# A change to a kernel

A Trainium2 kernel in Tile. Each change is traced through the code before it is run; then its result is given, and at the end why.

## The inputs

From the reference program:

~~~python
D_MODEL = 2048
BATCH = 1
SEQ = 256
DEPTH = 2
N_MIXERS = 2
N_MLA_LAYERS = (DEPTH + 1) // 2
N_SSM_LAYERS = DEPTH // 2
D_FF = 4 * D_MODEL
RMS_EPS = 1e-6
MLA_HEADS = 16
QK_NOPE_DIM = 128
QK_ROPE_DIM = 64
QK_HEAD_DIM = QK_NOPE_DIM + QK_ROPE_DIM
V_HEAD_DIM = 128
Q_LORA_RANK = 512
KV_LORA_RANK = 512
MLA_IN_DIM = Q_LORA_RANK + KV_LORA_RANK + QK_ROPE_DIM
ROPE_THETA = 10000.0
Q_BLOCK = 128
SSM_EXPAND = 2
SSM_D_INNER = SSM_EXPAND * D_MODEL
SSM_HEAD_DIM = 64
SSM_HEADS = SSM_D_INNER // SSM_HEAD_DIM
SSM_GROUPS = 8
SSM_HEADS_PER_GROUP = SSM_HEADS // SSM_GROUPS
SSM_STATE = 128
SSM_CONV_WIDTH = 4
SSM_CHUNK = 256
SSM_CONV_DIM = SSM_D_INNER + 2 * SSM_GROUPS * SSM_STATE
SSM_IN_DIM = SSM_D_INNER + SSM_CONV_DIM + SSM_HEADS
kernel_name = "hybrid_mla_mamba2_sqrelu_trunk"
~~~

The reference program's inputs, by name, type and shape:

~~~text
x: float32 [1, 256, 2048]
positions: int32 [1, 256]
mix_norm_g: float32 [2, 2048]
mlp_norm_g: float32 [2, 2048]
mlp_w_in: float32 [2, 2048, 8192]
mlp_w_out: float32 [2, 8192, 2048]
mla_w_in: float32 [1, 2048, 1088]
mla_q_norm_g: float32 [1, 512]
mla_w_uq: float32 [1, 512, 3072]
mla_kv_norm_g: float32 [1, 512]
mla_w_ukv: float32 [1, 512, 4096]
mla_qk_norm_q: float32 [1, 192]
mla_qk_norm_k: float32 [1, 192]
mla_w_o: float32 [1, 2048, 2048]
ssm_w_in: float32 [1, 2048, 10304]
ssm_conv_w: float32 [1, 4, 6144]
ssm_conv_b: float32 [1, 6144]
ssm_dt_bias: float32 [1, 64]
ssm_a_log: float32 [1, 64]
ssm_d: float32 [1, 64]
ssm_norm_g: float32 [1, 4096]
ssm_w_out: float32 [1, 4096, 2048]
~~~

## The kernel

This version passes the check below. Parts that the changes do not touch are left out, as marked.

~~~python
import math
from contextlib import ExitStack
import numpy as np
import concourse.bacc as bacc
import concourse.bass as bass
import concourse.tile as tile
from concourse import bass_utils, mybir
F32 = mybir.dt.float32
F32R = mybir.dt.float32r
I32 = mybir.dt.int32
AF = mybir.ActivationFunctionType
ALU = mybir.AluOpType
AX = mybir.AxisListType
PSUM = bass.MemoryType.PSUM
P = 128
S = 256
# ... lines 17 to 22 left out
GROUPS = 8
SCALE = HD ** -0.5
# ... lines 25 to 28 left out
def inv_two_pi_parts():
# ... lines 30 to 32 left out
    for _ in range(5):
# ... lines 34 to 36 left out
        parts.append(float(part))
# ... lines 38 to 45 left out
class Flow:
# ... lines 47 to 63 left out
    def halves(self, raw, n, step=None):
# ... lines 65 to 67 left out
        for o in range(0, n, step or n):
            v = slice(o, o + (step or n))
            self.last = nc.scalar.activation(h[:, v], raw[:, v], AF.Copy)
            nc.vector.tensor_tensor(lo[:, v], raw[:, v], h[:, v].bitcast(F32), ALU.subtract)
        return h, lo
    def narrow_halves(self, raw):
        nc = self.nc
        out = []
        for q, p in enumerate(("wh", "wl")):
# ... lines 77 to 79 left out
            nc.scalar.activation(v[:, :, 0], w, AF.Copy)
            nc.vector.tensor_tensor(v[:, :, 1], w, v[:, :, 0].bitcast(F32), ALU.subtract)
            out.append(t)
# ... lines 83 to 88 left out
    def next(self, key):
# ... lines 90 to 94 left out
        return u, self.split.pop(j)
# ... lines 96 to 106 left out
def classical(key, src, nk=4, n=512):
    def units(flow):
# ... lines 109 to 112 left out
        for k in range(0, nk, 2):
            ld = Load("raw", src[:, k * n:(k + 2) * n])
            first = key == ("ain", "q", 0)
            out.append(Unit(key, 2, n, [ld], lambda ld=ld, f=first: flow.halves(ld.tile, 2 * n, 512 if f else None)))
# ... lines 117 to 130 left out
        add = lambda out, a, b: nc.vector.tensor_tensor(st[out].tile, st[a].tile, st[b].tile, ALU.add)
# ... lines 132 to 156 left out
class Trunk:
    def __init__(self, tc, ctx, d, out):
        self.tc, self.nc, self.d, self.out = tc, tc.nc, d, out
        nc = self.nc
        pool = lambda name, bufs, **kw: ctx.enter_context(tc.tile_pool(name=name, bufs=bufs, **kw))
# ... lines 162 to 175 left out
    def name(self, s):
        self.uid += 1
        return f"{s}_{self.uid}"
    def later(self, n, fn):
        self.queue.append([n, fn])
# ... lines 181 to 208 left out
    def rsqrt(self, ssq, n, width, eps=EPS, scale=None):
# ... lines 210 to 214 left out
    def square_sum(self, src, acc, scale=1.0):
        n = src.shape[-1]
        junk = self.scratch()
        self.nc.scalar.activation(junk[:, :n], src, AF.Square, scale=scale, accum_out=acc)
    def split_out(self, h, lo, src):
        self.nc.scalar.activation(h, src, AF.Copy)
        self.nc.vector.tensor_tensor(lo, src, h.bitcast(F32), ALU.subtract)
    def transposes(self, src, h, lo, t, wide=True):
        sl = slice(t * P, (t + 1) * P)
# ... lines 224 to 229 left out
    def block(self, keys, lhs, n=512, accs=None, first=True, last=True):
        nc = self.nc
        if accs is None:
            accs = [self.acc_tile() for _ in range(2)]
# ... lines 234 to 266 left out
    def from_tiles(self, tiles, off=0):
        def lhs(kt, t):
            h, lo = tiles[(kt + off) // 4]
            sl = slice(t * P, (t + 1) * P)
# ... lines 271 to 281 left out
    def finalize(self, nb, accs, wide=True):
# ... lines 283 to 286 left out
        elif nb % 2 == 0:
            for t in range(2):
                self.nx[nb // 2, t] = [self.ktile(self.xtp).rearrange("p a b -> p (a b)").rearrange("p (k n) -> p k n", n=P)
                                       for _ in range(2)]
        for t in range(2):
# ... lines 292 to 296 left out
            nc.vector.tensor_tensor(x, accs[t], x, ALU.add)
            xg = self.scratch()
            nc.vector.tensor_tensor(xg, x, g, ALU.mult)
            self.square_sum(x, self.nx_ssq[:, t * 4 + nb:t * 4 + nb + 1])
            self.later(0, lambda h=h, lo=lo, xg=xg: self.transposed(xg, h, lo, wide))
    def boundary_end(self):
        self.xT = self.nx
        self.set_rstd(self.nx_ssq)
    def set_rstd(self, ssq):
        tot = self.stat(2)
        self.nc.vector.tensor_reduce(tot, ssq.rearrange("p (t n) -> p t n", t=2), AX.X, ALU.add)
        r = self.rsqrt(tot, 2, D)
        keep = self.rs_pool[self.phase % 2]
        self.phase += 1
        self.nc.gpsimd.tensor_copy(keep[:, 0:2], r)
        self.nc.gpsimd.tensor_scalar(keep[:, 2:4], r, 0.5, None, ALU.mult)
        self.rs = [keep[:, t:t + 1] for t in range(2)]
        self.rsh = [keep[:, 2 + t:3 + t] for t in range(2)]
    def add_residual(self, nb, accs):
        for t in range(2):
            x = self.x[t][nb]
            self.nc.vector.tensor_tensor(x, accs[t], x, ALU.add)
    def start(self, seq):
        nc, d = self.nc, self.d
        self.flow = Flow(nc, self.wp, seq, (6, 3))
        cst = self.c.tile([P, C_END], F32, name="cst")
        self.cst = cst
        self.ident = cst[:, C_ID:C_ID + P]
        self.mhalf = self.c.tile([P, 16], F32, name="mhalf")
        warm = self.s2.tile([P, 512], F32R, tag="s2", name="warm")
        nc.vector.memset(warm.bitcast(F32), 1.0)
        bank = self.sm.tile([P, 512], F32, tag="sm", name="warmed")
        for _ in range(WARM):
            nc.tensor.matmul(bank, warm[:, :P], warm, start=True, stop=True)
        nc.gpsimd.memset(self.mhalf, -0.5)
        nc.scalar.dma_start(cst[:, C_G0:C_GQ], d["cst"][:, C_G0:C_GQ])
        nc.scalar.activation(self.stat(1), self.mhalf[:, :1], AF.Copy)
        raws = [self.ktile(self.k4, F32) for _ in range(4)]
        parts = [(0, slice(k, k + 1)) for k in range(4)] + [(1, slice(0, 2)), (1, slice(2, 4)), (2, slice(0, 4)), (3, slice(0, 4))]
        def some_x():
            j, k = parts.pop(0)
            nc.sync.dma_start(raws[j][:, k], d["xT"][j][:, k])
        self.flow.load(2, ((0, 512), (512, 1024)), some_x)
        for u in range(3, 7):
            some_x()
            self.flow.load(u)
        self.pos = self.c.tile([P, 2], I32, name="pos")
        self.x = [[self.res.tile([P, 512], F32, name=f"x{t}{n}") for n in range(4)] for t in range(2)]
        self.rs_pool = [self.c.tile([P, 4], F32, name=f"rs{i}") for i in range(2)]
        self.phase = 0
        self.xT = [(self.ktile(self.xtp), self.ktile(self.xtp)) for _ in range(4)]
        def split_x(j, ks):
            h, lo = self.xT[j]
            for k in ks:
                g = cst[:, C_G0 + 4 * j + k:C_G0 + 4 * j + k + 1]
                if (j, k) == (0, 0):
                    nc.vector.tensor_scalar(h[:, k], raws[j][:, k], g, None, ALU.mult)
                else:
                    nc.scalar.activation(h[:, k], raws[j][:, k], AF.Copy, scale=g)
                nc.vector.scalar_tensor_tensor(lo[:, k], raws[j][:, k], g, h[:, k].bitcast(F32), ALU.mult, ALU.subtract)
        split_x(0, (0,))
        self.flow.convert(1)
        split_x(0, (1, 2))
        self.flow.convert(2)
        split_x(0, (3,))
        self.flow.load(7)
        nc.sync.dma_start(cst[:, :C_G0], d["cst"][:, :C_G0])
        nc.sync.dma_start(cst[:, C_GQ:], d["cst"][:, C_GQ:])
        nc.sync.dma_start(self.pos, d["pos"])
        split_x(1, range(4))
        ssq = self.stat(8)
        self.later(0, lambda: split_x(2, range(4)))
        self.later(1, lambda: split_x(3, range(4)))
        def stats(n):
            for t in range(2):
                nc.sync.dma_start(self.x[t][n], d["x"][t * P:(t + 1) * P, n * 512:(n + 1) * 512])
                self.square_sum(self.x[t][n], ssq[:, t * 4 + n:t * 4 + n + 1])
            if n == 3:
                self.set_rstd(ssq)
        for n, at in enumerate(X_AT):
# ... lines 377 to 383 stand in the diff
            self.mlp_body(mp, layer, gain)
    def combinations(self, mp, xa):
        nc = self.nc
        f, S = {}, {}
        def whole(i, t):
            pool = "rx" if len(f) < 3 else "ry"
            f[i, t] = self.flow.pools[pool].tile([P, 1024], F32, tag=pool, name=self.name("xf"))
            h, lo = (v.rearrange("p k n -> p (k n)").bitcast(F32) for v in xa[i, t])
            nc.vector.tensor_tensor(f[i, t], h, lo, ALU.add)
            return f[i, t]
        def put(name, src, pool):
            S[name] = [(self.ktile(self.xtp).rearrange("p a b -> p (a b)") if pool is None else
                        pool.tile([P, 1024], F32R, name=self.name("s" + name))).rearrange("p (k n) -> p k n", n=P)
                       for _ in range(2)]
            self.split_out(*[v.rearrange("p k n -> p (k n)") for v in S[name]], src)
        def less(out, a, b):
            nc.vector.tensor_tensor(out, a, b, ALU.subtract)
            return out
        def one():
            a21, a11 = whole(0, 1), whole(0, 0)
            a22 = whole(1, 1)
            less(a22, a21, a22)
            put("N5", a22, mp)
            f["s1"] = a22
        def two():
            put("N7", less(f[0, 1], f[0, 1], f[0, 0]), mp)
            put("N6", less(f[0, 0], f[0, 0], f["s1"]), mp)
            a12 = whole(1, 0)
            less(a12, a12, f[0, 0])
        def three():
            put("N3", f[1, 0], None)
        return S, (one, two, three)
    def mlp_body(self, mp, layer, gain):
        nc = self.nc
        xa, rs = self.xT, self.rs
        us = {}
        def hidden(r, pp, j, t):
            nc.scalar.activation(r, r, AF.Square)
            if (pp, j) not in us:
                us[pp, j] = (self.ktile(self.k4), self.ktile(self.k4))
            h, lo = us[pp, j]
            return lambda wide: self.transposes(r, h, lo, t, wide)
        def relu(src, t):
            r = self.scratch()
            nc.scalar.activation(r, src, AF.Relu, scale=rs[t])
            return r
        def lhs_x(kt, t):
            return [v[:, kt % 8] for v in xa[kt // 8, t]]
        def lhs_u(pp):
            return self.from_tiles([us[pp, 0], us[pp, 1]])
        S, steps = self.combinations(mp, xa)
        S["M1"], S["N4"], S["M2"] = xa[0, 0], xa[1, 1], xa[1, 0]
        out, bank, v, count = {}, {}, {}, {}
        due = []
        at = [0.0, 0.0]
        def when(us, fn):
            due.append((at[0] + us, fn))
        def move(us):
            at[0] += us
            for e in [e for e in due if e[0] <= at[0]]:
                due.remove(e)
                e[1]()
        def turn(r, p, j, t, us):
            fn = hidden(r, p, j, t)
            at[1] = max(at[0] + us, at[1] + TR_GAP)
            due.append((at[1], lambda: fn(False)))
        def pair_of_banks(pool):
            return [pool.tile([P, 512], F32, tag=pool.name, name=self.name(pool.name)) for _ in range(2)]
        def products(accs, key, lhs, kt, first, last):
            u, (h, lo) = self.flow.next(key)
            for q in range(2):
                k = 2 * kt + q
                wh, wl = h[:, q * 512:(q + 1) * 512], lo[:, q * 512:(q + 1) * 512]
                for t, b in enumerate(accs):
                    ah, al = lhs(k, t)
                    nc.tensor.matmul(b, ah, wh, start=first and q == 0, stop=False)
                    nc.tensor.matmul(b, ah, wl, start=False, stop=False)
                    nc.tensor.matmul(b, al, wh, start=False, stop=last and q == 1)
        sub = lambda o, a, b: nc.vector.tensor_tensor(o, a, b, ALU.subtract)
        plus = lambda o, a, b: nc.vector.tensor_tensor(o, a, b, ALU.add)
        def relu_in_place(r, t):
            nc.scalar.activation(r, r, AF.Relu, scale=rs[t])
            return r
        def after(name, p):
            if name == "M1":
                v["m1"] = self.scratch()
                nc.scalar.activation(v["m1"], bank["M1"], AF.Copy)
            elif name in ("N5", "N6"):
# ... lines 472 to 474 left out
                w, c, e = (self.scratch() for _ in range(3))
# ... lines 476 to 494 left out
        for tok in tokens:
            key = (tok[0], layer) + tok[1:]
            if tok[0] == "s":
                _, p, name, d = tok
# ... lines 499 to 505 left out
                products([bank[name]], key, lambda k, t: [x[:, k] for x in S[name]], d,
# ... lines 507 to 510 left out
            elif tok[0] == "c":
                _, p, j, o = tok
# ... lines 513 to 523 left out
            else:
                _, p, nb, o = tok
# ... lines 526 to 528 left out
                if o == 3:
                    self.add_residual(nb, out.pop(nb))
# ... lines 531 to 535 left out
        for nb in range(4):
            keys = [("mo", layer, 7, nb, q) for q in range(2)]
            if gain is None and nb == 3:
                self.last_block(keys, lhs_u(7))
                break
# ... lines 541 to 543 left out
            else:
                for t in range(2):
                    self.result(t, nb, slice(0, 512), accs[t])
# ... lines 547 to 552 left out
    def last_block(self, keys, lhs):
        units = [(wh, wl) for key in keys for nk, wh, wl, end in self.flow.piece(key)]
        for t, cols in ((0, slice(0, 512)), (1, slice(0, 256)), (1, slice(256, 512))):
# ... lines 556 to 563 left out
    def rope_tables(self, mp):
        nc = self.nc
        self.cc = mp.tile([P, 4, 64], F32, name="cc")
        self.ss = mp.tile([P, 4, 64], F32, name="ss")
        posf = self.stat(2)
        nc.vector.tensor_copy(posf, self.pos)
        ang = mp.tile([P, 2, 2, 32], F32, name="ang")
        inv = self.cst[:, C_INV:C_INV + 32]
        raw = mp.tile([P, 2, 32], F32, name="angr")
        for t in range(2):
            nc.vector.tensor_scalar(raw[:, t], inv, posf[:, t:t + 1], None, ALU.mult)
        hi = mp.tile([P, 2, 32], F32R, name="angh")
        nc.vector.tensor_copy(hi, raw)
        nc.vector.tensor_copy(ang[:, 0], hi.bitcast(F32))
        nc.vector.tensor_tensor(ang[:, 1], raw, hi.bitcast(F32), ALU.subtract)
        a2 = ang.rearrange("p a t f -> p (a t f)")
        tot = mp.tile([P, 128], F32, name="angs")
        pr = mp.tile([P, 128], F32, name="angp")
        rd = mp.tile([P, 128], F32, name="angq")
        def fraction(v, c=MAGIC):
            nc.vector.tensor_scalar(rd, v, c, c, ALU.add, ALU.subtract)
            nc.vector.tensor_tensor(v, v, rd, ALU.subtract)
# ... lines 586 to 598 left out
        nc.vector.tensor_scalar(rd[:, 0:64], f, MAGIC, MAGIC, ALU.add, ALU.subtract)
        nc.vector.tensor_tensor(f, f, rd[:, 0:64], ALU.subtract)
        nc.vector.tensor_scalar(f, f, 0.4999999, -0.4999999, ALU.min, ALU.max)
        self.later(3, lambda: self.rope_trig(mp, f, pr))
    def rope_trig(self, mp, f, pr):
# ... lines 604 to 606 left out
        with self.tc.issue_after(self.flow.last.ins):
            nc.scalar.activation(sn, f, AF.Sin, scale=2 * math.pi)
            nc.scalar.activation(cs, f, AF.Sin, scale=math.pi)
# ... lines 610 to 620 left out
    def rope(self, mp, x):
# ... lines 622 to 624 left out
        a = mp.tile([P, 4, 64], F32, tag="ropea", name=self.name("ra"), bufs=1).rearrange("p (t h) f -> p t h f", t=2)[:, :, 0:m]
        b = mp.tile([P, 4, 64], F32, tag="ropeb", name=self.name("rb"), bufs=1).rearrange("p (t h) f -> p t h f", t=2)[:, :, 0:m]
# ... lines 627 to 630 left out
    def latent(self, accs, gain, tiles):
        nc = self.nc
        ssq = self.stat(2)
        for t in range(2):
            self.square_sum(accs[t], ssq[:, t:t + 1], scale=self.rs[t])
# ... lines 636 to 640 left out
        for t in range(2):
            cn = self.scratch()
            nc.vector.scalar_tensor_tensor(cn, accs[t], r2[:, t:t + 1], g, ALU.mult, ALU.mult)
            fns.append(lambda t=t, cn=cn: self.transposes(cn, tiles[0], tiles[1], t))
        return fns
    def mla(self, gain):
        nc, d = self.nc, self.d
        with ExitStack() as ctx:
            mp = ctx.enter_context(self.tc.tile_pool(name="mla", bufs=1, reuse_waits="tile"))
            self.mla_body(mp, gain)
    def mla_body(self, mp, gain):
        nc, d = self.nc, self.d
        cq = [mp.tile([P, 4, 256], F32R, name=f"cq{i}") for i in range(2)]
        ckv = [mp.tile([P, 4, 256], F32R, name=f"ckv{i}") for i in range(2)]
        ir = mp.tile([P, P], F32R, name="ir")
        mr = mp.tile([P, P], F32R, name="mr")
        def setup():
            nc.scalar.activation(ir, self.ident, AF.Copy)
            nc.scalar.activation(mr, self.cst[:, C_MQ:C_MQ + P], AF.Copy)
            self.rope_tables(mp)
# ... lines 661 to 665 left out
        kro = mp.tile([P, 2, 64], F32, name="kro")
        krss = mp.tile([P, 4], F32, name="krss")
        kraw = mp.tile([P, 2, 64], F32, name="kraw")
# ... lines 669 to 677 left out
        self.rope(mp, kro.unsqueeze(2))
# ... lines 679 to 681 left out
        oT = [(self.ktile(self.k4), self.ktile(self.k4)) for _ in range(4)]
        U = [dict() for _ in range(UNITS)]
# ... lines 684 to 692 left out
        def q_norm(u):
            accs, r = U[u]["q"], U[u]["qr"]
            qn = mp.tile([P, 2, 2 * HD], F32, tag="qn", name=f"qn{u}", bufs=2)
# ... lines 696 to 701 left out
            self.rope(mp, qn[:, :, 256:384].rearrange("p t (h f) -> p t h f", h=2))
            U[u]["qn"] = qn
        def s0kv(u):
            accs = self.block([("ukv", u)], ckvT)
            v = mp.tile([P, 2, 2, P], F32, tag="v", name=f"v{u}", bufs=3)
# ... lines 707 to 711 left out
            for t in range(2):
                nc.scalar.activation(v[:, t].rearrange("p h f -> p (h f)"), accs[t][:, 256:512], AF.Copy)
            U[u]["kv"], U[u]["kr"], U[u]["v"] = accs, self.rsqrt(tot, 4, HD), v
        def k_norm(u):
            accs, r = U[u]["kv"], U[u]["kr"]
            kn = mp.tile([P, 2, 2 * HD], F32, tag="kn", name=f"kn{u}", bufs=2)
            for t in range(2):
                for h in range(2):
# ... lines 720 to 722 left out
                    nc.scalar.activation(kn[:, t, 256 + h * 64:320 + h * 64], kro[:, t], AF.Copy, scale=rc)
            U[u]["kn"] = kn
        def s1(u, name):
# ... lines 726 to 730 left out
            for i in range(2):
# ... lines 732 to 739 left out
                if i and name == "q":
                    for h in range(2):
                        r = slice(64 * h, 64 * h + 64)
                        nc.scalar.activation(dst[r, 2 + h], b[r, 0:256], AF.Copy)
                elif (i == 0) == (name == "q"):
                    nc.vector.tensor_copy(dst[:, 2 * i:2 * i + parts], v)
                else:
                    nc.scalar.activation(dst[:, 2 * i:2 * i + parts], v, AF.Copy)
            U[u][name + "T"] = dst
        def s2(u):
# ... lines 750 to 753 left out
            for h in range(2):
# ... lines 755 to 765 left out
                for i, (a, z) in enumerate(spans):
                    j = 2 * h + i
                    nc.scalar.activation(p[:, h * 384 + a:h * 384 + z], b[:, a:z], AF.Exp, bias=nm[:, j:j + 1],
                                         scale=SCALE, accum_out=sm[:, j:j + 1])
# ... lines 770 to 775 left out
        def s3(u):
            p = U[u]["p"]
            pT = self.ktile(self.xtp, F32).rearrange("p a b -> p (a b)")
            for h in range(2):
                b = self.bank()
                for i in range(3):
                    nc.tensor.transpose(b[:, i * P:(i + 1) * P], p[:, h * 384 + i * P:h * 384 + (i + 1) * P], self.ident)
                if h == 0:
                    nc.vector.tensor_copy(pT[:, 0:384], b[:, 0:384])
                else:
                    nc.scalar.activation(pT[:, 384:768], b[:, 0:384], AF.Copy)
            U[u]["pT"] = pT
        def s4(u):
            pT, v = U[u]["pT"], U[u]["v"]
            b = self.bank()
            for h in range(2):
                o = h * 256
                nc.tensor.matmul(b[:, o:o + 256], v[:, 0, h], pT[:, h * 384:h * 384 + 256], start=True, stop=False)
                nc.tensor.matmul(b[:, o + P:o + 256], v[:, 1, h], pT[:, h * 384 + 256:h * 384 + 384], start=False, stop=True)
            h, lo = oT[u // 2]
            k = (u % 2) * 2
            self.split_out(h[:, k:k + 2], lo[:, k:k + 2], b.rearrange("p (k n) -> p k n", k=2))
            U[u].clear()
        lhs = self.from_tiles(oT)
        wo = lambda nb, qs: [("wo", q, nb) for q in qs]
        def wob(nb, q, accs=None):
            return self.block(wo(nb, [q]), self.from_tiles(oT, 4 * q), accs=accs, first=q == 0, last=q == 3)
        s0q(0)
        s0q(1)
        q_stats(0)
        q_stats(1)
        for fn in lat:
            fn()
        q_norm(0)
        q_norm(1)
        for u in range(UNITS):
            if 0 < u and u + 1 < UNITS:
                s0q(u + 1)
                q_stats(u + 1)
            if u == UNITS - 1:
                a0 = wob(0, 0)
            if u >= 2:
                s3(u - 2)
            if u >= 1:
                s1(u - 1, "k")
            if 0 < u and u + 1 < UNITS:
                q_norm(u + 1)
            s0kv(u)
            if u >= 2:
                s4(u - 2)
            if u >= 1:
                s2(u - 1)
            s1(u, "q")
            k_norm(u)
        self.boundary_begin(gain, True)
        a1 = wob(1, 0)
        s1(UNITS - 1, "k")
        s3(UNITS - 2)
        wob(0, 1, a0)
        s4(UNITS - 2)
        s2(UNITS - 1)
        wob(1, 1, a1)
        s3(UNITS - 1)
        wob(0, 2, a0)
        s4(UNITS - 1)
        wob(1, 2, a1)
        wob(0, 3, a0)
        self.finalize(0, a0)
        wob(1, 3, a1)
        self.finalize(1, a1)
        for nb in (2, 3):
            self.finalize(nb, self.block(wo(nb, range(4)), lhs))
        self.boundary_end()
    def ssm(self, gain):
        with ExitStack() as ctx:
            sp = ctx.enter_context(self.tc.tile_pool(name="ssm", bufs=1, reuse_waits="tile"))
            dp = ctx.enter_context(self.tc.tile_pool(name="cum", bufs=1, space=bass.MemoryType.DRAM))
            self.ssm_body(sp, dp, gain)
    def ssm_body(self, sp, dp, gain):
        nc, d, cst = self.nc, self.d, self.cst
        xT = self.from_tiles(self.xT)
        rs, rsh = self.rs, self.rsh
        rs2 = self.rs_pool[(self.phase - 1) % 2][:, 0:2]
# ... lines 859 to 870 stand in the diff
        far = [None] * GROUPS
        def setup():
            nc.vector.tensor_copy(tri[:, 0:P], cst[:, C_TRI:C_TRI + P])
            nc.gpsimd.memset(tri[:, P:256], 1.0)
            nc.scalar.activation(aneg, cst[:, C_ALOG:C_ALOG + 64], AF.Exp)
        self.later(0, setup)
        def conv(ev, ct, dst, lag, after):
            def half(j):
                b = self.bank(early[0])
                for k in range(2):
                    for t in range(2):
                        o = k * 256 + t * P
                        nc.tensor.transpose(b[:, o:o + P], ev[t][:, (2 * j + k) * P:(2 * j + k + 1) * P], self.ident)
                a = self.scratch()
                for k in range(2):
                    c = ct + 2 * j + k
                    wc = lambda i: cst[:, C_CW + 4 * c + i:C_CW + 4 * c + i + 1]
                    s, o = b[:, k * 256:(k + 1) * 256], a[:, k * 256:(k + 1) * 256]
                    nc.scalar.activation(o, s, AF.Identity, bias=cst[:, C_CB + c:C_CB + c + 1], scale=wc(3))
                    for i in (2, 1, 0):
                        m = 3 - i
                        nc.vector.scalar_tensor_tensor(o[:, m:256], s[:, 0:256 - m], wc(i), o[:, m:256], ALU.mult, ALU.add)
                th = self.scratch()
                nc.scalar.activation(th, a, AF.Tanh, scale=0.5)
                nc.vector.scalar_tensor_tensor(dst(j), th, 1.0, a, ALU.add, ALU.mult)
            self.later(lag, lambda: half(0))
            self.later(lag + 1, lambda: half(1))
            if after:
                self.later(lag + 5, after)
        def evac(accs):
            ev = []
            for t in range(2):
                e = self.scratch()
                nc.scalar.activation(e, accs[t], AF.Copy, scale=rs[t])
                ev.append(e)
            return ev
        def bc_block(name, i):
            accs = self.block([("si", name, i, q) for q in range(4)], xT)
            t = self.ktile(self.k4, F32)
            fm[name, i] = t
            conv(evac(accs), (32 if name == "B" else 40) + 4 * i,
                 lambda j: t[:, 2 * j:2 * j + 2].rearrange("p a b -> p (a b)"), 0, None)
        def dt_block():
            self.narrow_block(("si", "dt", 0, 0), self.xT, dt_chain)
        def dt_chain(b):
            v, e, s, z, q = (sp.tile([P, 2, 64], F32, name=f"dt{i}") for i in range(5))
            for t in range(2):
                nc.vector.scalar_tensor_tensor(v[:, t], b[:, t * 64:(t + 1) * 64], rs[t], cst[:, C_DTB:C_DTB + 64],
                                               ALU.mult, ALU.add)
            nc.scalar.activation(e, v, AF.Abs)
            nc.scalar.activation(e, e, AF.Exp, scale=-1.0)
            nc.vector.tensor_scalar(s, e, 2.0, None, ALU.add)
            nc.vector.reciprocal(s, s)
            nc.vector.tensor_tensor(s, s, e, ALU.mult)
            nc.vector.tensor_tensor(z, s, s, ALU.mult)
            nc.vector.tensor_scalar(q, z, 1.0 / 17, None, ALU.mult)
            for c in (15, 13, 11, 9, 7, 5, 3):
                nc.vector.scalar_tensor_tensor(q, q, 1.0 / c, z, ALU.add, ALU.mult)
            nc.vector.scalar_tensor_tensor(q, q, 1.0, s, ALU.add, ALU.mult)
            nc.vector.tensor_scalar(v, v, 0.0, None, ALU.max)
            nc.vector.scalar_tensor_tensor(dt, q, 2.0, v, ALU.mult, ALU.add)
            la = sp.tile([P, 2, 64], F32, name="la")
            for t in range(2):
                nc.vector.scalar_tensor_tensor(la[:, t], dt[:, t], -1.0, aneg, ALU.mult, ALU.mult)
            cum = sp.tile([64, S], F32, name="cum")
            def cums():
                b = self.bank(False)
# ... lines 938 to 953 stand in the diff
                nc.vector.tensor_scalar(edge[:, 1], edge[:, 1], 2.0, None, ALU.mult)
            self.later(2, cums)
        def cb_group(g):
            B, C = fm["B", g // 4][:, g % 4], fm["C", g // 4][:, g % 4]
# ... lines 958 to 967 stand in the diff
            ev = evac(accs)
            fmx = [None, None]
            def dst(j):
# ... lines 971 to 977 stand in the diff
                        o = (k % 2) * 256 + t * P
                        nc.tensor.transpose(b[:, k * P:(k + 1) * P], fmx[k // 2][:, o:o + P], self.ident)
# ... lines 980 to 1026 stand in the diff
                        if t:
                            nc.gpsimd.tensor_tensor(x, x, far[g], ALU.add)
                        nc.vector.scalar_tensor_tensor(x, x, 0.5, y[t], ALU.mult, ALU.add)
                    ready.add(g)
            self.later(1, product)
        yT = [None] * GROUPS
        def z_block(g):
            accs = self.block([("si", "z", g, q) for q in range(4)], xT)
            ng = self.gain_tile(d["sng"][g])
            ssq = self.stat(2)
            ws = []
            for t in range(2):
                w = self.scratch()
                nc.scalar.activation(w, accs[t], AF.Tanh, scale=rsh[t])
                nc.vector.scalar_tensor_tensor(w, w, 1.0, accs[t], ALU.add, ALU.mult)
                ws.append(w)
            yT[g] = (self.ktile(self.k4), self.ktile(self.k4))
            def gate():
                if g not in ready:
                    self.later(0, gate)
                    return
                for t in range(2):
                    x = xg[g][t]
                    nc.gpsimd.tensor_tensor(x, ws[t], x, ALU.mult)
                    self.square_sum(x, ssq[:, t:t + 1], scale=rs[t])
                rr = self.rsqrt(ssq, 2, 512, 4 * EPS)
                r = self.stat(2)
                nc.vector.tensor_tensor(r, rr, rs2, ALU.mult)
                for t in range(2):
                    nc.vector.scalar_tensor_tensor(ws[t], xg[g][t], r[:, t:t + 1], ng, ALU.mult, ALU.mult)
                    self.later(0, lambda t=t: self.transposes(ws[t], yT[g][0], yT[g][1], t, False))
                self.later(0, lambda: gated.add(g))
            self.later(1, gate)
        def o_block(i, nb):
            assert 2 * i in gated and 2 * i + 1 in gated
            return self.block([("so", 2 * i + q, nb) for q in range(2)], self.from_tiles(yT[2 * i:2 * i + 2]))
        bc_block("B", 0)
        dt_block()
        bc_block("B", 1)
        bc_block("C", 0)
        bc_block("C", 1)
        for g in range(GROUPS):
            self.later(2 + g % 2 + 4 * (g // 2), lambda g=g: cb_group(g))
        self.pump = pump
        for step in SSM_ORDER:
            kind, i = step[0], int(step[1])
            if step == "x2":
                early[0] = False
            if kind == "x":
                x_block(i)
            elif kind == "z":
                z_block(i)
            elif i < 3:
                for nb in range(4) if len(step) == 2 else ((0, 1) if step[2] == "a" else (2, 3)):
                    self.add_residual(nb, o_block(i, nb))
            else:
                self.boundary_begin(gain, True)
                for pair in ((0, 1), (2, 3)):
                    accs = {}
                    for nb in pair:
                        accs[nb] = self.block([("so", 6, nb)], self.from_tiles(yT[6:8]), last=False)
                    for nb in pair:
                        self.block([("so", 7, nb)], self.from_tiles(yT[7:8]), accs=accs[nb], first=False)
# ... lines 1090 to 1096 stand in the diff
WARM = 7
LATE5 = ()
TR = (10, 8, 7, 7, 5)
TR_GAP = 4
PAUSE = 2.7
def merged(p, blocks):
    main = [(n, d) for d in range(4) for n in ("M1", "N7", "N5", "N6") if n != "N5" or d not in LATE5]
    late = [(n, d) for d in range(4) for n in ("N5", "N4") if n == "N4" or d in LATE5]
    second = [(n, d) for d in range(4) for n in ("M2",)] + [("N3", d) for d in range(4)]
    units = [(b, o) for b, n in blocks for o in range(n)]
    vector = {"M1": 1.22, "N4": 1.22, "M2": 1.22, "N3": 1.22}
    pe = 28 * 1.36 + 2.72 * len(units) + 16 * 0.11
    ve = (40 - len(LATE5)) * 1.22 + 1.22 * len(units) + 1.37 * len(blocks) + 11 * 0.68
    t = work = 0.0
    rest, done, out = -9.0, {}, []
    def ready(n, d):
        if n in ("N4", "N5"):
            return t >= done.get(("N6", d), 1e9) + 12 or (n, d) in main
        if n == "M2":
            return t >= done.get(("M1", 3), 1e9) + 7
        if n == "N3":
            return t >= max(done.get((q, 3), 1e9) for q in ("N5", "N6")) + 7
        return True
    while main or late or second or units:
        op = next((q for q in (late, main, second) if q and ready(*q[0])), None)
        filler = t >= rest and len(units) > (4 if p == 7 and op else 0)
        if filler and (op is None or work > t * ve / pe - 2):
            b, o = units.pop(0)
            out.append(b + (o,))
            t, work = t + 2.72, work + 1.22
            if not units or units[0][0] != b:
                rest, work = t + (PAUSE if b[0] == "o" else 10), work + 1.37
        else:
            if op is None:
                op = late or second
            n, d = op.pop(0)
            out.append(("s", p, n, d))
            t, work = t + 1.36, work + (1.22 if n == "N5" and d in LATE5 else vector.get(n, 2.44))
            done[n, d] = t
            if n in ("N5", "N6") and d == 3 and {("N5", 3), ("N6", 3)} <= set(done):
                work += 2.73
            elif d == 3 and n in ("N4", "M2", "N3"):
                work += 0.68
    return out
def plan():
    out = [("c", 0, 0, o) for o in range(8)]
    for p in range(1, 8):
        first = [(("o", p - 2, 3), 4)] if p > 1 else [(("c", 0, 1), 8)]
        out += merged(p, first + [(("o", p - 1, nb), 4) for nb in range(4 if p == 7 else 3)])
    return out
def sequence(d):
    seq = []
    add = lambda *a: seq.append(classical(*a))
    for q in range(4):
        add(("ain", "q", q), d["ain"][q, 0])
    add(("ain", "r", 0), d["ainr"], 16, 64)
    for q in range(4):
        add(("ain", "c", q), d["ain"][q, 1])
    uq = lambda u: add(("uq", u), d["uq"][u], 4, 384)
    ukv = lambda u: add(("ukv", u), d["ukv"][u])
    wo = lambda nb, qs: [add(("wo", q, nb), d["wo"][q, nb]) for q in qs]
    uq(0)
    uq(1)
    for u in range(UNITS):
        if 0 < u and u + 1 < UNITS:
            uq(u + 1)
        if u == UNITS - 1:
            wo(0, (0,))
        ukv(u)
    wo(1, (0,))
    for q in range(1, 4):
        wo(0, (q,)), wo(1, (q,))
    wo(2, range(4)), wo(3, range(4))
    def mlp(i):
        mi, mo = d[f"mi{i}"], d[f"mo{i}"]
        unit = [seven(i, p, mi) for p in range(8)]
        for tok in plan():
            if tok[0] == "s":
                seq.append(lambda flow, t=tok: [unit[t[1]](flow, *t[2:])])
            else:
                kind, p, j, o = tok
                src = mi[o // 2, 2 * p + j] if kind == "c" else mo[2 * p + o // 2, j]
                seq.append(part((kind, i) + tok[1:], src[:, (o % 2) * 1024:(o % 2) * 1024 + 1024]))
# ... lines 1180 to 1182 left out
    mlp(0)
# ... lines 1184 to 1201 left out
    mlp(1)
    return seq
def trunk(tc, d, out):
    with ExitStack() as ctx:
        ctx.enter_context(tc.manual_schedule(engines={mybir.EngineType.PE}))
        k = Trunk(tc, ctx, d, out)
        k.start(sequence(d))
        k.mla(d["g"][0])
        k.mlp(0, d["g"][1])
        k.ssm(d["g"][2])
        k.mlp(1, None)
# ... lines 1213 to 1220 left out
def kernel(x, positions, mix_norm_g, mlp_norm_g, mlp_w_in, mlp_w_out,
# ... lines 1222 to 1226 left out
    x = f(x).reshape(S, D)
    a = {}
    a["x"] = np.ascontiguousarray(x)
    a["xT"] = np.ascontiguousarray(x.T.reshape(4, 4, P, S).transpose(0, 2, 1, 3))
# ... lines 1231 to 1256 left out
        np.eye(P, dtype=np.float32), f(mix_norm_g)[0].reshape(16, P).T, rep(f(mla_qk_norm_q)[0]), rep(f(mla_qk_norm_k)[0]),
# ... lines 1258 to 1262 left out
    out = nc.dram_tensor("out", (S, D), F32, kind="ExternalOutput").ap()
# ... lines 1264 to 1266 left out
    return res.results[0]["out"].reshape(1, S, D)
~~~

## The check

Each version is built for the chip and then run in the instruction-level simulator with its race detector on. The run must end, and the outputs must be finite and agree with the reference within bounds. A version can fail by a data race, a semaphore race, a deadlock, NaN or inf, wrong values, a read of memory that it has not written, or a refusal by the build. The simulator fills memory that was never written with NaN and refuses most reads of bytes that still belong to an earlier tile. Tile gives a tile its slot at its first write; tiles of one tag take their slots in the order in which the code first writes them, while other ready work may be reordered; a deadlock over slots is found when the kernel is built.

## Change 1, to the kernel above

~~~diff
--- before.py
+++ after.py
@@ -377,7 +377,7 @@
             self.later(at, lambda n=n: stats(n))
     def mlp(self, layer, gain):
         with ExitStack() as ctx:
-            mp = ctx.enter_context(self.tc.tile_pool(name="mlp", bufs=1, reuse_waits="tile")); mp.tile([P, 3200], F32, name="pad")
+            mp = ctx.enter_context(self.tc.tile_pool(name="mlp", bufs=1, reuse_waits="tile"))
             for name, n in (("rx", 4), ("ry", 1)):
                 self.flow.pools[name] = ctx.enter_context(self.tc.tile_pool(name=name, bufs=n, reuse_waits="tile"))
             self.flow.ahead = (4, 3)
@@ -859,12 +859,12 @@
         tri = sp.tile([P, 256], F32, name="tri")
         aneg = sp.tile([P, 64], F32, name="aneg")
         dt = sp.tile([P, 2, 64], F32, name="dt")
-        ncum = sp.tile([P, 2, 64], F32, name="ncum")
+        cumT = sp.tile([P, 2, 64], F32, name="cumT")
         edge = sp.tile([P, 2, 64], F32, name="edge")
-        cumD = dp.tile([64, S], F32, name="cumD")
+        cumD = dp.tile([32, 2 * S], F32, name="cumD")
         cb = [None] * GROUPS
         fm = {}
-        xg = [None] * GROUPS
+        xg, xd = [None] * GROUPS, [None] * GROUPS
         yps = {}
         early = [True]
         hq, ready, gated = [], set(), set()
@@ -938,16 +938,16 @@
                 nc.tensor.matmul(b[:64, 0:256], la[:, 0], tri, start=True, stop=False)
                 nc.tensor.matmul(b[:64, P:256], la[:, 1], tri[:, 0:P], start=False, stop=True)
                 nc.scalar.activation(cum, b[:64, 0:256], AF.Copy)
-                nc.scalar.dma_start(cumD, cum)
+                nc.scalar.dma_start(cumD.rearrange("a (b s) -> (a b) s", b=2), cum)
                 self.later(0, back)
             def back():
                 b = self.bank(False)
                 for t in range(2):
                     nc.tensor.transpose(b[:, t * 64:(t + 1) * 64], cum[:, t * P:(t + 1) * P], self.ident[:64, :64])
                 nc.tensor.matmul(b[:, 128:192], tri[:, P:256], la[:, 0], start=True, stop=True)
-                nc.vector.tensor_scalar(ncum.rearrange("p t h -> p (t h)"), b[:, 0:128], -1.0, None, ALU.mult)
+                nc.vector.tensor_copy(cumT.rearrange("p t h -> p (t h)"), b[:, 0:128])
                 for t in range(2):
-                    nc.vector.tensor_tensor(edge[:, t], b[:, 128:192], ncum[:, t], ALU.add)
+                    nc.vector.tensor_tensor(edge[:, t], b[:, 128:192], cumT[:, t], ALU.subtract)
                 nc.scalar.activation(edge[:, 0], edge[:, 0], AF.Exp)
                 nc.scalar.activation(edge[:, 1], edge[:, 1], AF.Exp, scale=-1.0)
                 nc.vector.tensor_tensor(edge[:, 0], edge[:, 0], dt[:, 0], ALU.mult)
@@ -958,10 +958,10 @@
             b = self.bank(early[0])
             nc.tensor.matmul(b[:, 0:256], B[:, 0:P], C, start=True, stop=True)
             nc.tensor.matmul(b[:, 256:384], B[:, P:256], C[:, P:256], start=True, stop=True)
-            t = sp.tile([P, 384], F32, name=f"cb{g}")
-            for o in (0, 256):
-                nc.vector.scalar_tensor_tensor(t[:, o:o + P], b[:, o:o + P], 0.125, tri[:, 0:P], ALU.mult, ALU.mult)
-            nc.scalar.activation(t[:, P:256], b[:, P:256], AF.Copy, scale=0.125)
+            t = sp.tile([P, 3, P], F32, name=f"cb{g}")
+            for i in range(2):
+                nc.vector.scalar_tensor_tensor(t[:, i], b[:, 2 * i * P:2 * i * P + P], 0.125, tri[:, 0:P], ALU.mult, ALU.mult)
+            nc.scalar.activation(t[:, 2], b[:, P:256], AF.Copy, scale=0.125)
             cb[g] = t
         def x_block(g):
             accs = self.block([("si", "x", g, q) for q in range(4)], xT)
@@ -971,7 +971,9 @@
                 fmx[j] = self.scratch()
                 return fmx[j]
             def back():
-                xg[g] = []
+                xg[g], xd[g] = [], []
+                heads_of = lambda v: v.rearrange("p (h f) -> p h f", h=8)
+                spread = lambda v: v[:, 8 * g:8 * g + 8].unsqueeze(2).to_broadcast([P, 8, 64])
                 for t in range(2):
                     b = self.bank(False)
                     for k in range(4):
@@ -980,47 +982,46 @@
                     x = sp.tile([P, 512], F32, tag="xtm", name=f"xtm{g}_{t}", bufs=6)
                     nc.scalar.activation(x, b, AF.Copy)
                     xg[g].append(x)
+                    w = sp.tile([P, 512], F32, tag="xd", name=f"xd{g}_{t}", bufs=4)
+                    nc.vector.tensor_tensor(heads_of(w), heads_of(b), spread(dt[:, t]), ALU.mult)
+                    xd[g].append(w)
                 dg = self.gain_tile(d["dsk"][g])
-                for i in range(8):
+                for i in range(0, 8, 2):
                     hq.append((g, i, dg))
-                heads_of = lambda v: v.rearrange("p (h f) -> p h f", h=8)
-                spread = lambda v: v[:, 8 * g:8 * g + 8].unsqueeze(2).to_broadcast([P, 8, 64])
                 xw = self.scratch()
                 nc.gpsimd.tensor_tensor(heads_of(xw), heads_of(xg[g][0]), spread(edge[:, 0]), ALU.mult)
                 def across():
                     b = self.bank(False)
-                    nc.tensor.matmul(b, cb[g][:, P:256], xw, start=True, stop=True)
+                    nc.tensor.matmul(b, cb[g][:, 2], xw, start=True, stop=True)
                     far[g] = sp.tile([P, 512], F32, tag="far", name=f"far{g}", bufs=2)
                     nc.vector.tensor_tensor(heads_of(far[g]), heads_of(b), spread(edge[:, 1]), ALU.mult)
                 self.later(1, across)
             conv(ev, 4 * g, dst, 0, back)
+        turns = [0]
         def pump():
-            for _ in range(2 if len(hq) > HEAD_BACKLOG else 1):
-                if hq:
-                    g, i, dg = hq.pop(0)
-                    head(g, i, dg)
-                    if i == 7:
-                        break
+            turns[0] += 1
+            if hq and (len(hq) > HEAD_BACKLOG or turns[0] % 2):
+                head(*hq.pop(0))
         def head(g, i, dg):
             h = 8 * g + i
-            cm = sp.tile([P, S], F32, tag="cm", name=f"cm{h}", bufs=4)
-            nc.sync.dma_start(cm, cumD[h:h + 1].to_broadcast([P, S]))
-            m = sp.tile([P, 256], F32, tag="mt", name=f"mt{h}", bufs=6)
-            half = lambda t: m[:, t * P:(t + 1) * P]
-            for t in range(2):
-                nc.vector.tensor_scalar(half(t), cm[:, t * P:(t + 1) * P], ncum[:, t, h:h + 1], 0.0, ALU.add, ALU.min)
-            nc.scalar.activation(m, m, AF.Exp)
-            for t in range(2):
-                nc.vector.scalar_tensor_tensor(half(t), half(t), dt[:, t, h:h + 1], cb[g][:, 256 * t:256 * t + P],
-                                               ALU.mult, ALU.mult)
+            m = sp.tile([P, 2, 2, P], F32, tag="cm", name=f"cm{h}", bufs=4)
+            nc.sync.dma_start(m.rearrange("p a t n -> p (a t n)"), cumD[h // 2:h // 2 + 1].to_broadcast([P, 2 * S]))
+            for k in range(2):
+                for t in range(2):
+                    nc.scalar.activation(m[:, k, t], m[:, k, t], AF.Relu, bias=cumT[:, t, h + k:h + k + 1], scale=-1.0)
+            nc.scalar.activation(m, m, AF.Exp, scale=-1.0)
+            v = m.rearrange("p a t n -> p a (t n)")
+            scores = cb[g][:, 0:2].rearrange("p t n -> p (t n)").unsqueeze(1).to_broadcast([P, 2, 2 * P])
+            nc.vector.tensor_tensor(v, v, scores, ALU.mult)
             def product():
                 if i == 0:
                     yps[g] = [self.yp.tile([P, 512], F32, tag="yp", name=f"y{g}_{t}") for t in range(2)]
                 y = yps[g]
-                o = slice(i * 64, (i + 1) * 64)
-                for t in range(2):
-                    nc.tensor.matmul(y[t][:, o], half(t), xg[g][t][:, o], start=True, stop=True)
-                if i == 7:
+                for k in range(2):
+                    o = slice((i + k) * 64, (i + k + 1) * 64)
+                    for t in range(2):
+                        nc.tensor.matmul(y[t][:, o], m[:, k, t], xd[g][t][:, o], start=True, stop=True)
+                if i == 6:
                     for t in range(2):
                         x = xg[g][t]
                         nc.gpsimd.tensor_tensor(x, x, dg, ALU.mult)
@@ -1090,7 +1091,7 @@
                         self.finalize(nb, accs[nb], False)
                 self.boundary_end()
 X_AT = (1, 2, 3, 3)
-HEAD_BACKLOG = 4
+HEAD_BACKLOG = 2
 SSM_ORDER = ["x0", "x1", "x2", "z0", "x3", "z1", "x4", "z2", "o0", "x5", "z3", "x6", "z4", "o1",
              "x7", "z5", "z6", "o2a", "z7", "o2b", "o3"]
 B12 = "raw"
~~~

### Trace

1. The hunks, in order.
- `mlp`: drops the unwritten 3200-float `pad` tile from pool `mlp`.
- `ssm_body` head: `ncum` becomes `cumT`, `cumD` becomes DRAM [32, 512], and the list `xd` is new.
- `cums`/`back`: the store goes through a rearranged `cumD`; `cumT` is a plain copy of PSUM and `edge` uses subtract.
- `cb_group`: the tile becomes [P, 3, 128] with the blocks reordered.
- `x_block.back`: new tag `xd` (bufs 4, [P, 512]) written from PSUM bank `b`; `hq` gets pairs i = 0, 2, 4, 6.
- `across`: reads `cb[g][:, 2]`.
- `pump`: new counter `turns`, at most one `head` per call.
- `head`/`product`: tag `cm` grows to [P, 2, 2, 128], tag `mt` goes, ScalarE Relu takes a pointer bias, and the matmuls read `xd`.
- `HEAD_BACKLOG` goes from 4 to 2.

2. `pad`. Nothing writes or reads it, and a slot comes at first write. It has no wait of its own, and the pool cannot grow.

3. `cumD` layout. `"a (b s) -> (a b) s", b=2` gives 64 rows of 256. Head r lands at row r // 2, column (r % 2)·256, flat offset r·256. In `head`, h = 8g + i is even, so `cumD[h // 2]` holds heads h and h+1. First: h = 0, row 0. Middle: g = 3, i = 4, h = 28, row 14. Last: h = 62, row 31 of 32. The destination order `p (a t n)` gives `m[:, k, t, n]` = cum[h+k, t·128+n]. The source repeats over partitions, which the Trainium skill, DMA: Bandwidth & Descriptors, allows for a source. The one store writes all 16384 floats of a pool tile, so the load's dependency is tracked.

4. `cumT` and `edge`. Old: total + (−cum). New: `b[:, 128:192]` − `cumT[:, t]`, the same value with one PSUM input. `tensor_copy` writes all 128 columns before the subtract. No printed line still names `ncum`.

5. Decay. Old: exp(min(cm − cum_p, 0)). New: Relu(−cm + cum_p) = max(cum_p − cm, 0), then Exp with scale −1, which is exp(min(cm − cum_p, 0)). The Exp argument is at most 0, so no inf arises. The bias is a [P, 1] fp32 SBUF slice with h + k at most 63. Four Relu calls cover all 512 columns before the Exp.

6. `cb`. i = 0 reads `b[:, 0:128]` and i = 1 reads `b[:, 256:384]`, the two diagonal blocks, masked by `tri[:, 0:P]`. `t[:, 2]` takes `b[:, 128:256]`, which `across` now reads as `cb[g][:, 2]`. `scores` merges slots 0 and 1 into 256 contiguous columns, matching `(t n)` in `v`, and repeats them over k with step 0. Both SBUF inputs start at partition 0. Is `cb[g]` set in time? `across` needed it within the same few turns before, and heads now issue no earlier.

7. `dt`. Old: decay · dt[p, t, h] · cb as lhsT, times x. The partition p is the contracted token, so dt can move to the other operand: `xd` = `b` · `spread(dt[:, t])`, columns 8g to 8g+7 repeated over 64. The product is unchanged. `b` is fully written by four 128-column transposes. ScalarE copies `b` and VectorE now reads it too; Tile serializes two engines on one bank of a tile. `dt` is written in `dt_chain`, called before any `x_block`. `xg` is still the copy scaled by `dg` at `i == 6`, the last pair.

8. Matmuls. Columns `o` run 0:64 and 64:128 for i = 0, and 384:448 and 448:512 for i = 6, so all 512 are written. Each has `start=True, stop=True`. By the Trainium skill, PSUM — Partial Sum Buffer, such a matmul clears bits and not data, so earlier columns survive. Both operands are fp32 in SBUF.

9. Slots of `xd`. Four slots hold two groups, where `xtm` holds three. `xd{g}_0` takes a slot released by group g−2's matmuls at i = 6. PE order is the code's order under `manual_schedule`. If `back(g)` is traced before `product(g−2, 6)`, is there a cycle? The multiply waits on later PE work while it holds bank `b`, and `across` and following transposes need banks and VectorE results. So the pace of `pump` decides.

10. Pace. Let a block give T turns; it has four keys, and `self.later(2 + g % 2 + 4 * (g // 2), ...)` spaces by 4, but the lines that call `pump` and run `queue` are left out. Old rate: 2 heads per turn above a backlog of 4 heads, else 1. New rate: 1 pair per turn above 2 pairs, else 1 pair every second turn. In heads the two rates agree, and the old `break` at i = 7 only slowed the old code.

11. By hand, with T = 4 as a working figure. `back(g)` runs a fixed lag after block `x{g}`. x0, x1 and x2 are consecutive. At back(0) hq = 4. The next four turns pop at 4 and at 3, then one more on the odd turn, leaving 1. At back(1) hq = 5, with group 0's last pair in front. It pops in the next turn at the latest and its `product` follows two turns later, so turn 3 at worst. back(2) comes at turn 4, after `product(0, 6)`. hq is then 5: one pair of group 1, then group 2. z0 lies between x2 and x3, so back(3) is 8 turns on and group 1 is long done. From there a z or o block separates every two x blocks up to x7, so group g−2 has two full gaps. Under this figure the slots are free in trace order, narrowly at g = 2.

12. Slots of `cm`. Each `m` lives from its DMA to `product`, two turns later. At one `head` per turn two are live, against 4 slots. `product(g, 0)` takes `yp` tiles after `product(g−1, 6)` was traced, since `hq` and the lag are first in, first out.

13. `gated`. The assert in `o_block` needs groups 0 and 1 by o0, which comes five blocks after x2. Group 7 has z5, z6, o2a and z7 to drain, and `gate` requeues until `ready`. The rates of step 10 leave these margins as they were, to within a turn.

14. Space in `ssm`, per partition. Removed: `cm` 4 × 1024 and `mt` 6 × 1024, 10240 bytes. Added: `cm` 4 × 2048 and `xd` 4 × 2048, 16384 bytes. Net growth is 6144 bytes. The other pools' sizes are left out, so the total cannot be formed. The 12800-byte `pad` in `mlp` suggests some slack there, but the `ssm` phase has other pools.

15. Weighing. The arithmetic, indices and operands close in steps 3 to 8. Two risks stay open on unseen lines: the 6144 bytes of growth, which would be a build refusal, and a slot cycle on `xd` at group 2. The riskiest new access is the write of `xd2_0` into the slot of `xd0_0`. It is closed by `pump`, which drains group 0 before back(2): one pair per turn while `len(hq) > HEAD_BACKLOG`, else one on each odd turn. No printed line shows a certain fault, so the forecast is a pass.

Verdict before the run: it passes the check (chance of passing: 66 in 100).

### Result

The version passed the check. It also gave the right result on a Trainium2 chip.

## Why change 1 passed

A near version produced NaN or inf:

~~~text
NonfiniteError: dt.float32@cm0_10135_set:[[512, 128], [1, 128]]_acted has 4222 nonfinite elements, 25.76904296875%
~~~

From that version to this one:

~~~diff
--- before.py
+++ after.py
@@ -860,5 +860,5 @@
         aneg = sp.tile([P, 64], F32, name="aneg")
         dt = sp.tile([P, 2, 64], F32, name="dt")
-        ncum = sp.tile([P, 2, 64], F32, name="ncum")
+        cumT = sp.tile([P, 2, 64], F32, name="cumT")
         edge = sp.tile([P, 2, 64], F32, name="edge")
         cumD = dp.tile([32, 2 * S], F32, name="cumD")
@@ -946,7 +946,7 @@
                     nc.tensor.transpose(b[:, t * 64:(t + 1) * 64], cum[:, t * P:(t + 1) * P], self.ident[:64, :64])
                 nc.tensor.matmul(b[:, 128:192], tri[:, P:256], la[:, 0], start=True, stop=True)
-                nc.vector.tensor_scalar(ncum.rearrange("p t h -> p (t h)"), b[:, 0:128], -1.0, None, ALU.mult)
+                nc.vector.tensor_copy(cumT.rearrange("p t h -> p (t h)"), b[:, 0:128])
                 for t in range(2):
-                    nc.vector.tensor_tensor(edge[:, t], b[:, 128:192], ncum[:, t], ALU.add)
+                    nc.vector.tensor_tensor(edge[:, t], b[:, 128:192], cumT[:, t], ALU.subtract)
                 nc.scalar.activation(edge[:, 0], edge[:, 0], AF.Exp)
                 nc.scalar.activation(edge[:, 1], edge[:, 1], AF.Exp, scale=-1.0)
@@ -1009,8 +1009,9 @@
             for k in range(2):
                 for t in range(2):
-                    nc.scalar.activation(m[:, k, t], m[:, k, t], AF.Exp, bias=ncum[:, t, h + k:h + k + 1])
+                    nc.scalar.activation(m[:, k, t], m[:, k, t], AF.Relu, bias=cumT[:, t, h + k:h + k + 1], scale=-1.0)
+            nc.scalar.activation(m, m, AF.Exp, scale=-1.0)
             v = m.rearrange("p a t n -> p a (t n)")
             scores = cb[g][:, 0:2].rearrange("p t n -> p (t n)").unsqueeze(1).to_broadcast([P, 2, 2 * P])
-            nc.vector.scalar_tensor_tensor(v, v, 1.0, scores, ALU.min, ALU.mult)
+            nc.vector.tensor_tensor(v, v, scores, ALU.mult)
             def product():
                 if i == 0:
~~~

The fragile place is the decay in `head`. `la` is `dt` times −1.0 times `aneg`, which is never positive, so `cum` falls along the sequence. On a diagonal block the entries above the causal mask have cm − cum_p positive, and it can be large.

This version clamps before the exponential. `AF.Relu` with `bias=cumT[...]` and `scale=-1.0` gives max(cum_p − cm, 0), and `nc.scalar.activation(m, m, AF.Exp, scale=-1.0)` then sees an argument of at most 0. Every factor is at most 1, and the masked zeros in `scores` stay zero.

The near version ran `AF.Exp, bias=ncum[...]` on the raw difference and applied `ALU.min` with 1.0 only afterwards. The message names `cm0`, the tile `m` of h = 0, with pattern `[[512, 128], [1, 128]]`: one 128-column slice `m[:, k, t]`. In the near version that is the output of that Exp; the other writes of `m`, the DMA and the multiply, cover all 512 columns. 4222 of its 16384 elements (25.77 %) were nonfinite.

The rule comes from the code and the message: the clamp must precede Exp, because the run stops on inf in an intermediate result. The original kernel was protected by `ALU.add, ALU.min` against 0.0 before its Exp. The other two hunks only flip the sign convention to suit the Relu. The near version on a chip: not run.

The trace in hindsight. The forecast was right, though the trace ranked the `xd` slots and space as the top risks. Step 5 held the point that the near version broke: "The Exp argument is at most 0, so no inf arises." One clause of step 6 is false: "heads now issue no earlier". After `back(0)` the old `pump` issues heads 0 and 1, then 2 and 3, then 4 alone and 5 alone, while the new one can issue 4 and 5 together on the third turn if that turn is odd. With T = 4 the new code can also reach the first head of group 2 on the second turn after `back(2)`, where the old code, held by its `break` at i = 7, reached it on the third. In step 13, five blocks lie between x2 and o0, so o0 is the sixth block after x2. Neither slip touches the verdict.

Steps 10 to 13 rested on left-out lines (the callers of `pump` and `queue`), and step 11 on a guessed T = 4. Step 14 could not form the total; its 6144 bytes recount correctly (16384 − 10240). The pass settles both open doubts for this build: the growth fits, and `xd` with `bufs=4` forms no slot cycle. It also settles the timing of `cb[g]` in step 6 and the `gated` assert in step 13.

To carry over. When a masked decay exp(a − b) is rearranged, check that the clamp still stands before the Exp and not after it, and work out the sign of the argument on the masked side of the block, where it can overflow.
